# A change to a kernel

A Trainium2 kernel in raw Bass. Each change is traced through the code before it is run; then its result is given, and at the end why.

## The inputs

From the reference program:

~~~python
D_MODEL = 1024
BATCH = 1
SEQ = 512
DEPTH = 2
N_MIXERS = 2
EPS = 1e-6
Q_BLOCK = 128
NEG_INF = -1e30
MEM_LEN = 256
XATTN_HEADS = 4
XATTN_WIDTH = D_MODEL // 4
XATTN_HEAD_DIM = XATTN_WIDTH // XATTN_HEADS
TOKEN_MIX_WIDTH = D_MODEL - XATTN_WIDTH
QK_NOPE_DIM = 64
QK_ROPE_DIM = 32
QK_HEAD_DIM = QK_NOPE_DIM + QK_ROPE_DIM
V_HEAD_DIM = 64
MLA_HEADS = TOKEN_MIX_WIDTH // V_HEAD_DIM
Q_LORA_RANK = D_MODEL // 4
KV_LORA_RANK = D_MODEL // 8
MLA_IN = Q_LORA_RANK + KV_LORA_RANK + QK_ROPE_DIM
ROPE_THETA = 10000.0
POOL_WINDOWS = (2, 4, 8, 16)
POOL_GROUPS = len(POOL_WINDOWS)
POOL_GROUP_WIDTH = TOKEN_MIX_WIDTH // POOL_GROUPS
N_EXPERT_GROUPS = 4
EXPERTS_PER_GROUP = 8
N_EXPERTS = N_EXPERT_GROUPS * EXPERTS_PER_GROUP
TOP_K = 2
D_EXPERT = D_MODEL // 4
kernel_name = 'hybrid_mla_pool_memxattn_hmoe'
_drawn_inputs = setup_inputs
def setup_inputs(seed: int = 0) -> dict:
    key = jax.random.key(seed)
    ks = iter(jax.random.split(key, 32))
    f32 = jnp.float32
    n_mla = (DEPTH + 1) // 2
    n_pool = DEPTH // 2
    def w(shape, fan_in):
        return jax.random.normal(next(ks), shape, f32) * (fan_in ** -0.5)
    def gain(shape, s=0.05):
        return 1.0 + s * jax.random.normal(next(ks), shape, f32)
    x = jax.random.normal(next(ks), (BATCH, SEQ, D_MODEL), f32)
    mem = jax.random.normal(next(ks), (BATCH, MEM_LEN, D_MODEL), f32)
    offset = jax.random.randint(next(ks), (BATCH, 1), 0, 4096, dtype=jnp.int32)
    positions = (offset + jnp.arange(SEQ, dtype=jnp.int32)[None, :]).astype(jnp.int32)
    return {
        'x': x,
        'mem': mem,
        'positions': positions,
        'g_mix': gain((DEPTH, D_MODEL)),
        'w_in_mla': w((n_mla, D_MODEL, MLA_IN + XATTN_WIDTH), D_MODEL),
        'g_q_lat': gain((n_mla, Q_LORA_RANK)),
        'w_uq': w((n_mla, Q_LORA_RANK, MLA_HEADS * QK_HEAD_DIM), Q_LORA_RANK),
        'g_kv_lat': gain((n_mla, KV_LORA_RANK)),
        'w_ukv': w((n_mla, KV_LORA_RANK, MLA_HEADS * (QK_NOPE_DIM + V_HEAD_DIM)), KV_LORA_RANK),
        'w_in_pool': w((n_pool, D_MODEL, TOKEN_MIX_WIDTH + XATTN_WIDTH), D_MODEL),
        'w_pool_mix': w((n_pool, POOL_GROUPS, POOL_GROUP_WIDTH, POOL_GROUP_WIDTH), POOL_GROUP_WIDTH),
        'pool_scale': gain((n_pool, TOKEN_MIX_WIDTH), 0.1),
        'g_mem': gain((D_MODEL,)),
        'w_mem_kv': w((D_MODEL, 2 * XATTN_WIDTH), D_MODEL),
        'w_o': w((DEPTH, D_MODEL, D_MODEL), D_MODEL),
        'g_ffn': gain((DEPTH, D_MODEL)),
        'w_router_group': w((DEPTH, D_MODEL, N_EXPERT_GROUPS), D_MODEL),
        'b_router_group': 0.01 * jax.random.normal(next(ks), (DEPTH, N_EXPERT_GROUPS), f32),
        'w_router_expert': w((DEPTH, D_MODEL, N_EXPERTS), D_MODEL),
        'b_router_expert': 0.01 * jax.random.normal(next(ks), (DEPTH, N_EXPERTS), f32),
        'w_expert_gate': w((DEPTH, N_EXPERTS, D_MODEL, D_EXPERT), D_MODEL),
        'w_expert_up': w((DEPTH, N_EXPERTS, D_MODEL, D_EXPERT), D_MODEL),
        'w_expert_down': w((DEPTH, N_EXPERTS, D_EXPERT, D_MODEL), D_EXPERT),
        'g_final': gain((D_MODEL,)),
    }
def setup_inputs(seed=0):
    import zlib
    import numpy as np
    out = dict(_drawn_inputs(seed))
    spreads = {}
    factors = {'b_router_group': 6.074, 'g_mem': 3.908}
    for name, (base, spread) in spreads.items():
        noise = np.random.default_rng([zlib.crc32(name.encode()), seed]).standard_normal(out[name].shape)
        drawn = base * np.exp(spread * noise) if base else spread * noise
        out[name] = __import__('jax').numpy.asarray(drawn.astype(out[name].dtype))
    for name, factor in factors.items():
        out[name] = (out[name] * factor).astype(out[name].dtype)
    return out
~~~

## The kernel

This version passes the check below. Parts that the changes do not touch are left out, as marked.

~~~python
from contextlib import ExitStack
import numpy as np
import concourse.bass as bass
from concourse import mybir
F32 = mybir.dt.float32
F32R = mybir.dt.float32r
BF16 = mybir.dt.bfloat16
I32 = mybir.dt.int32
ALU = mybir.AluOpType
ACT = mybir.ActivationFunctionType
AX = mybir.AxisListType
P = 128
EPS = 1e-6
# ... lines 14 to 16 left out
XHEADS = 4
# ... lines 18 to 20 left out
RING = 4
NO_TOKEN = 1 << 20
def program(nc, x, mem, positions, g_mix, w_in_mla, g_q_lat, w_uq, g_kv_lat, w_ukv, w_in_pool, w_pool_mix,
            pool_scale, g_mem, w_mem_kv, w_o, g_ffn, w_router_group, b_router_group, w_router_expert,
            b_router_expert, w_expert_gate, w_expert_up, w_expert_down, g_final, out):
    S, D = x.shape[1:]
    M = mem.shape[1]
    NT, MT, KD = S // P, M // P, D // P
    QR, KVR = g_q_lat.shape[1], g_kv_lat.shape[1]
    XW = w_mem_kv.shape[1] // 2
    XD = XW // XHEADS
    MW = D - XW
    ROPE = w_in_mla.shape[2] - QR - KVR - XW
    HALF = ROPE // 2
    VD = 64
    NOPE = 64
    H = MW // VD
    QKD = NOPE + ROPE
    ZW = w_in_mla.shape[2]
    ZA = QR + KVR + ROPE
    KQ = QR // P
# ... lines 42 to 44 left out
    NR = GROUPS + E
# ... lines 46 to 53 left out
    with ExitStack() as ctx:
# ... lines 55 to 61 left out
        def sem(name):
            if name not in sems:
                sems[name] = ctx.enter_context(nc.semaphore(name))
            return sems[name]
# ... lines 66 to 68 left out
        X = sb("X", [P, NT, D])
        XN = sb("XN", [P, NT, D])
        HT = sb("HT", [P, KD * S])
        WIN = sb("WIN", [P, KD * D])
        WE = sb("WE", [P, RING, 3 * KD * FE])
        T = sb("T", [P, 5376])
        MK = sb("MK", [P, XW // P, M])
        MV = sb("MV", [P, MT, XW])
        WR = sb("WR", [P, KD, NR])
        ident = sb("ident", [P, P])
        identb = sb("identb", [P, P], BF16)
        causal = sb("causal", [P, P], BF16)
        before = sb("before", [P, P], BF16)
# ... lines 82 to 93 left out
        GN = sb("GN", [P, 3, KD])
# ... lines 95 to 97 left out
        stat = sb("stat", [P, 64])
        wtok = sb("wtok", [P, 2, NT])
        def view(base, at, *shape):
            n = int(np.prod(shape))
            v = base[:, at:at + n]
            if len(shape) == 2:
                v = v.rearrange("p (a b) -> p a b", a=shape[0])
            if len(shape) == 3:
                v = v.rearrange("p (a b c) -> p a b c", a=shape[0], b=shape[1])
            return v
# ... lines 108 to 115 stand in the diff
        ZS = view(WIN, KD * ZW, NT, ZW)
        w_q = view(WEflat, RB, KQ, H * QKD)
        w_kv = view(WEflat, RB + 2304, H * 2 * VD)
        QLT = view(WEflat, RB + 3840, KQ, S)
        KVT = view(WEflat, RB + 4864, S)
        TBL = view(WEflat, RB + 5376, S)
# ... lines 122 to 137 left out
        tbl_tok = view(T, 512, NT, P)
# ... lines 139 to 155 left out
        YS = view(T, 2 * D, 2, D)
        SG = view(T, 4 * D, 2, FE)
        AT = over("T", 4 * D + 2 * FE, "hidden_T", [P, 2, 2, KF * SLOTS], F32R)
        GU = 2 * KD * FE
        GU_HI = over("WIN", 0, "gate_up_hi", [P, 2, GU], F32R)
# ... lines 161 to 167 stand in the diff
        LS = view(T, 256, NT, GROUPS)
# ... lines 169 to 183 left out
        def bank(i, *shape):
            v = banks[i][:, :]
            if shape:
                v = v[:, 0:int(np.prod(shape))].rearrange("p (a b) -> p a b", a=shape[0])
            return v
        def wide(ap, *shape):
            return ap.to_broadcast(list(shape))
        def wait(eng, name, count):
            if not isinstance(count, int) or count > 0:
                eng.wait_ge(sem(name), count)
        def feat(w):
# ... lines 195 to 201 stand in the diff
                          "y_full", "ys_act", "ys_dve"]
# ... lines 203 to 220 stand in the diff
                    sp.dma_start(WE[:, u, j * KD * FE:(j + 1) * KD * FE], src).then_inc(sem(f"gu_in_{u}"), 16)
            def load_down(l, u, e):
# ... lines 223 to 229 stand in the diff
                sp.dma_start(WR[:, :, 0:GROUPS], w_router_group[l].rearrange("(p k) n -> p k n", p=P))\
                    .then_inc(sem("wr_in"), 16)
                sp.dma_start(WR[:, :, GROUPS:], w_router_expert[l].rearrange("(p k) n -> p k n", p=P))\
                    .then_inc(sem("wr_in"), 16)
                if l == 0:
                    sp.wait_ge(sem("mixed"), H)
                else:
                    sp.wait_ge(sem("d_full"), 2 * len(WINDOWS))
                sp.dma_start(gain, row(g_ffn[l]).to_broadcast([P, D])).then_inc(sem("gain_in"), 16)
                for t in range(NT):
                    sp.wait_ge(sem("xn"), TILES[2 * l + 2] + t + 1)
                    if t == 0:
                        for u in range(1, RING):
                            load_gate_up(l, u, u)
                            if u + 1 < RING:
                                load_down(l, u, u)
                    sp.dma_start(xn_dram[l][t * P:(t + 1) * P, :], XN[:, t, :]).then_inc(sem("xn_out"), 16)
                sp.wait_ge(sem("slot_scattered"), 16 * 2 * NT * (l + 1))
                sp.dma_start(SIDX[0:SLOTS, :].rearrange("s (r e) -> s r e", r=ROUNDS),
                             slot_dram[l].rearrange("(r s e) a -> s r (e a)", r=ROUNDS, s=SLOTS))\
                    .then_inc(sem("sidx_in"), 16)
                def load_ahead(u, e):
                    sp.wait_ge(sem("gu_full"), e + 1 if isinstance(e, int) else sp.snap(e + 1))
                    load_gate_up(l, u, e + RING if isinstance(e, int) else sp.snap(e + RING))
# ... lines 254 to 274 left out
                for t in range(NT):
# ... lines 276 to 278 left out
                    if l == 0 and t == NT - 1:
                        sp.dma_start(w_pool.rearrange("p k n -> p (k n)"), feat(w_in_pool[0]))\
                            .then_inc(sem("w_pool_in"), 16)
                        sp.dma_start(w_mix[0:HW].rearrange("p (g c) n -> p g c n", c=2),
                                     w_pool_mix[0].rearrange("g (c p) n -> p g c n", c=2)).then_inc(sem("w_mix_in"), 16)
# ... lines 284 to 290 stand in the diff
            sp.wait_ge(sem("out_done"), 16 * NT)
        @block.gpsimd
        def _(pool):
            steps = [0]
            def link(ins):
                steps[0] += 1
# ... lines 297 to 303 stand in the diff
                pool.dma_start(posi, positions[0].rearrange("(t p) -> p t", p=P)).then_inc(sem("small_in"), 16)
                for l in range(2):
                    pool.dma_start(bias_r[:, l, 0:GROUPS], row(b_router_group[l]).to_broadcast([P, GROUPS]))\
                        .then_inc(sem("small_in"), 16)
                    pool.dma_start(bias_r[:, l, GROUPS:], row(b_router_expert[l]).to_broadcast([P, E]))\
# ... lines 309 to 320 left out
            pool.memset(stat[:, 48:49], 0.0).then_inc(sem("constants"), 1)
# ... lines 322 to 338 left out
            pool.wait_ge(sem("z_key"), NT)
# ... lines 340 to 343 left out
            def head_weights(s, h, used):
                if used is not None:
                    pool.wait_ge(sem("k_full"), used)
                src = w_q[:, :, bass.ds(h * QKD, QKD)]
                pool.tensor_copy(wqh[s][:, :, 0:QKD], src).then_inc(sem("wh_ready"), 1)
# ... lines 349 to 354 left out
            pool.wait_ge(sem("w_qkv_in"), 32)
# ... lines 356 to 371 left out
            for l in range(2):
# ... lines 373 to 380 left out
                pool.wait_ge(sem("router_full"), l + 1)
# ... lines 382 to 438 left out
                pool.sem_inc(sem("moe_done"), 1)
# ... lines 440 to 482 stand in the diff
                XP, XPT = (XP0, XPT0) if l == 0 else (XP1, XPT1)
                def exponentials(h):
                    p = h % 2
                    act.wait_ge(sem("x_max"), 2 * XHEADS * l + 2 * h + 2)
                    if h >= 2:
                        act.wait_ge(sem("xp_T"), MT * (XHEADS * l + h - 1))
                        act.wait_ge(sem("x_inv"), XHEADS * l + h - 1)
                    for t in range(NT):
                        s = bank(2 * p + t // 2)[:, (t % 2) * M:(t % 2 + 1) * M]
                        act.activation(XP[p][:, t, :], s, ACT.Exp, bias=stat[:, 24 + 4 * p + t:25 + 4 * p + t],
                                       accum_out=stat[:, 32 + 4 * p + t:33 + 4 * p + t]).then_inc(sem("x_exp"), 1)
# ... lines 494 to 497 left out
                for h in range(XHEADS):
                    act.wait_ge(sem("xp_T"), MT * (XHEADS * l + h) + 1)
                    if h >= 1:
                        act.wait_ge(sem("xo_full"), XHEADS * l + h)
                    act.activation(XPT[:, 0, :], bank(4), ACT.Copy).then_inc(sem("xpt_act"), 1)
                    if h + 2 < XHEADS:
                        exponentials(h + 2)
            def mix_turned(l):
                for k in range(0, KD, 2):
                    act.wait_ge(sem("mixT_full"), KD * l + k + 1)
                    act.activation(hT[:, k, :], bank(0), ACT.Copy).then_inc(sem("mixT_act"), 1)
            def head_nope(s, h):
                wait(act, "scores_full", 3 * h)
                act.wait_ge(sem("q_full"), h + 1)
                act.activation(qT[s][0:NOPE, :], bank(4)[0:NOPE, :], ACT.Copy).then_inc(sem("q_nope"), 1)
                act.wait_ge(sem("k_full"), h + 1)
                act.activation(kT[s][0:NOPE, :], bank(5)[0:NOPE, :], ACT.Copy).then_inc(sem("k_nope"), 1)
            SLOT_OF = [(1, 0, 0), (2, 0, 128), (1, 128, 384), (0, 0, 768)]
            def head_exp(p, h):
# ... lines 517 to 519 left out
                for t in range(NT):
                    b, at, to = SLOT_OF[t]
                    n = (t + 1) * P
                    act.wait_ge(sem("row_max"), 4 * h + (2, 3, 2, 4)[t])
                    act.activation(PR[p][:, to:to + n], bank(b)[:, at:at + n], ACT.Exp, bias=stat[:, 16 + t:17 + t],
                                   accum_out=stat[:, 32 + 4 * p + t:33 + 4 * p + t]).then_inc(sem("probs"), 1)
            def head_pt(t, h):
                act.wait_ge(sem("p_T"), 4 * h + t + 1)
                wait(act, "o_done", 4 * h + t - 1)
                act.activation(PT[:, PT_AT[t]:PT_AT[t] + (t + 1) * P], bank(7)[:, 0:(t + 1) * P], ACT.Copy)\
# ... lines 530 to 546 stand in the diff
                    .then_inc(sem("lat_squares"), 1)
                act.wait_ge(sem("lat_squares"), 2 * t + 1)
                act.activation(PR[0][:, 0:KVR], ZS[:, t, QR:QR + KVR], ACT.Square, accum_out=stat[:, 28 + t:29 + t])\
                    .then_inc(sem("lat_squares"), 1)
# ... lines 551 to 556 stand in the diff
            act.wait_ge(sem("lat_T"), 3)
            act.activation(KVT, bank(2), ACT.Copy, scale=gkv[:, 0:1]).then_inc(sem("lat_ready"), 1)
            for t in range(NT):
                act.wait_ge(sem("v_full"), 2 * t + 1)
                act.activation(V[:, t, 0:MW // 2], bank(0)[:, 0:MW // 2], ACT.Copy).then_inc(sem("v_act"), 1)
            cross_attention(0)
            act.wait_ge(sem("xo_full"), XHEADS)
# ... lines 564 to 584 left out
            def experts(l):
# ... lines 586 to 592 left out
                def split_down(u, e, lap):
# ... lines 594 to 596 left out
                    for k in range(KF):
                        act.activation(DOWN_HI[:, b, k * D:(k + 1) * D], WE[:, u, GU + k * D:GU + (k + 1) * D],
                                       ACT.Copy).then_inc(sem("down_hi"), 1)
# ... lines 600 to 604 left out
                def rows_hi(u, e):
# ... lines 606 to 608 left out
                    act.activation(XGT[:, b, 0, :], bank(b), ACT.Copy).then_inc(sem("x_hi"), 1)
# ... lines 610 to 667 left out
            for t in range(NT):
                act.wait_ge(sem("zp_full"), 2 * t + 1)
                act.activation(U[:, t, 0:512], bank(2 + 2 * (t % 2)), ACT.Copy).then_inc(sem("u_act"), 1)
            act.wait_ge(sem("qcT_full1"), 1)
            act.activation(QCT1[:, 0, :], bank(0), ACT.Copy).then_inc(sem("qct_act"), 1)
# ... lines 673 to 684 left out
        def _(dve):
            steps = [0]
            def link(ins):
# ... lines 688 to 722 stand in the diff
                XPT = XPT0 if l == 0 else XPT1
                def maxima(h):
                    p = h % 2
                    if h >= 2:
                        dve.wait_ge(sem("x_exp"), NT * (XHEADS * l + h - 1))
                    for j in range(2):
                        dve.wait_ge(sem("xs_full"), 2 * XHEADS * l + 2 * h + j + 1)
# ... lines 730 to 734 left out
                for h in range(XHEADS):
                    p = h % 2
                    dve.wait_ge(sem("x_exp"), NT * (XHEADS * l + h + 1))
# ... lines 738 to 741 left out
                    dve.wait_ge(sem("xp_T"), MT * (XHEADS * l + h) + 2)
                    if h >= 1:
                        dve.wait_ge(sem("xo_full"), XHEADS * l + h)
                    dve.tensor_copy(XPT[:, 1, :], bank(5)).then_inc(sem("xpt_dve"), 1)
                    dve.wait_ge(sem("x_inv"), XHEADS * l + h + 1)
                    dve.wait_ge(sem("xo_full"), XHEADS * l + h + 1)
                    r = stat[:, 40 + 4 * p:44 + 4 * p].rearrange("p (t a) -> p t a", a=1)
                    dve.tensor_tensor(XN[:, :, MW + h * XD:MW + (h + 1) * XD], bank(6 + p, NT, XD),
                                      wide(r, P, NT, XD), ALU.mult).then_inc(sem("xmix"), 1)
            def mix_turned(l):
                for k in range(1, KD, 2):
                    dve.wait_ge(sem("mixT_full"), KD * l + k + 1)
                    dve.tensor_copy(hT[:, k, :], bank(1)).then_inc(sem("mixT_dve"), 1)
            def residual(l):
                for t in range(NT):
                    for j in range(2):
# ... lines 758 to 763 stand in the diff
                    dve.wait_ge(sem("constants"), 4)
                logits = bank(6, NT, NR)
                b = bias_r[:, l, :].rearrange("p (a n) -> p a n", a=1)
                link(dve.tensor_tensor(LG, logits, wide(b, P, NT, NR), ALU.add))
# ... lines 768 to 791 left out
                dve.tensor_reduce(small[:, 0:4], SEL, AX.X, ALU.max).then_inc(sem("second"), 1)
# ... lines 793 to 802 left out
                dve.tensor_tensor(AB, A1, A2, ALU.add).then_inc(sem("assigned"), 1)
# ... lines 804 to 837 left out
            def experts(l):
# ... lines 839 to 860 left out
                def rows_out(u, e, turn):
# ... lines 862 to 864 left out
                    dve.tensor_copy(YS[0:SLOTS, b, D // 2:], bank(7)[0:SLOTS, :]).then_inc(sem("ys_dve"), 1)
# ... lines 866 to 898 left out
                for t in range(NT):
                    dve.wait_ge(sem(f"yl_in_{t}"), 32 * (l + 1))
                    for j in range(2):
                        ins = dve.scalar_tensor_tensor(
                            out=X[:, t, :], in0=YL[t][:, j, :], scalar=wtok[:, j, t:t + 1],
                            in1=X[:, t, :], op0=ALU.mult, op1=ALU.add)
# ... lines 905 to 910 stand in the diff
                return (dve.tensor_tensor(a[lo, :], src[hi, :], TBL[hi, :], ALU.mult),
# ... lines 912 to 920 stand in the diff
            c3 = float(np.float32(two_pi - c1 - c2))
# ... lines 922 to 946 left out
            sin = trig[:, 1, :].rearrange("p (t i) -> p t i", t=NT)
# ... lines 948 to 958 stand in the diff
            dve.tensor_scalar(stat[:, 24:28], stat[:, 24:28], 1.0 / QR, EPS, ALU.mult, ALU.add).then_inc(sem("lat_var"), 1)
            dve.tensor_scalar(stat[:, 28:32], stat[:, 28:32], 1.0 / KVR, EPS, ALU.mult, ALU.add).then_inc(sem("lat_var"), 1)
            dve.wait_ge(sem("lat_root"), 1)
            link(dve.reciprocal(stat[:, 40:48], stat[:, 32:40]))
            link(dve.tensor_scalar(stat[:, 40:44], stat[:, 40:44], QSCALE, None, ALU.mult))
            for t in range(NT):
# ... lines 965 to 970 stand in the diff
            dve.wait_ge(sem("lat_T"), 6)
            for s in range(2):
                for ins in rope(bank(5), kT[s], qT[s]):
                    link(ins)
                ins = dve.tensor_tensor(kT[s][NOPE:QKD, :], kT[s][NOPE:QKD, :], qT[s][NOPE:QKD, :], ALU.add)
# ... lines 976 to 991 left out
            SLOT_OF = [(1, 0, 1), (2, 0, 2), (1, 128, 1), (0, 0, 3)]
# ... lines 993 to 1004 left out
            def head_out(p, h, col):
                dve.wait_ge(sem("probs"), 4 * h + 4)
                dve.reciprocal(stat[:, 40:44], stat[:, 32 + 4 * p:36 + 4 * p]).then_inc(sem("inv_sum"), 1)
# ... lines 1008 to 1033 left out
            head_pt(2, H - 1)
# ... lines 1035 to 1045 stand in the diff
                dve.wait_ge(sem("zp_full"), 2 * t + 2)
                dve.tensor_copy(U[:, t, 512:MW], b[:, 0:MW - 512]).then_inc(sem("u_dve"), 1)
                dve.tensor_scalar(QC[:, t, :], b[:, MW - 512:512], XSCALE, None, ALU.mult).then_inc(sem("u_dve"), 1)
# ... lines 1049 to 1052 left out
            for g, w in enumerate(WINDOWS):
                dve.scalar_tensor_tensor(out=band0[:, g, :], in0=ramp[:, g, :], scalar=float(w), in1=band0[:, g, :],
                                         op0=ALU.mult, op1=ALU.mult).then_inc(sem("band_scaled"), 1)
            dve.wait_ge(sem("band_scaled"), len(WINDOWS))
            for g, w in enumerate(WINDOWS):
                for m, n in ((band, P), (band0, 16)):
                    dve.scalar_tensor_tensor(out=m[:, g, 0:n], in0=ident[:, 0:n], scalar=-float(w), in1=m[:, g, 0:n],
                                             op0=ALU.mult, op1=ALU.add).then_inc(sem("bands_ready"), 1)
# ... lines 1061 to 1065 left out
            for t in range(NT):
                for j in range(2):
                    dve.wait_ge(sem("y_pool"), 2 * t + j + 1)
                    c = slice(j * MW // 2, (j + 1) * MW // 2)
                    dve.tensor_tensor(XN[:, t, c], bank(2 + 2 * (t % 2) + j)[:, 0:MW // 2], scale_b[:, c], ALU.mult)\
                        .then_inc(sem("pool_mixed"), 1)
# ... lines 1072 to 1085 stand in the diff
                    for t in range(NORM_TILES[n]):
                        if k == 0:
# ... lines 1088 to 1093 stand in the diff
                for t in range(NT):
                    for j, (a, b) in enumerate(splits):
                        free(t, j)
                        for k in range(KD):
                            if t == 0 and j == 0:
                                wait_turned(n, k)
                            ins = pe.matmul(bank(banks_of(t, j))[:, 0:b - a], hT[:, k, t * P:(t + 1) * P],
                                            w[:, k, a:b], start=(k == 0), stop=(k == KD - 1))
                        ins.then_inc(sem(full), 1)
            def cross_attention(l):
                QCT = QCT0 if l == 0 else QCT1
                XP, XPT = (XP0, XPT0) if l == 0 else (XP1, XPT1)
                def scores(h):
                    at = slice((h % 2) * XD, (h % 2 + 1) * XD)
                    if h >= 2:
                        pe.wait_ge(sem("x_exp"), NT * XHEADS * l + NT * (h - 1))
# ... lines 1110 to 1116 left out
                for h in range(XHEADS):
                    p = h % 2
                    pe.wait_ge(sem("x_exp"), NT * XHEADS * l + NT * (h + 1))
                    for c in range(MT):
                        if h >= 1:
                            pe.wait_ge(sem("xpt_act" if c == 0 else "xpt_dve"), XHEADS * l + h)
# ... lines 1123 to 1128 left out
                    pe.wait_ge(sem("xpt_act"), XHEADS * l + h + 1)
                    pe.wait_ge(sem("xpt_dve"), XHEADS * l + h + 1)
                    if h >= 2:
                        pe.wait_ge(sem("xmix"), XHEADS * l + h - 1)
# ... lines 1133 to 1137 left out
            def output_projection(l):
                pe.wait_ge(sem("xmix"), XHEADS * l + XHEADS)
# ... lines 1140 to 1145 left out
                pe.wait_ge(sem("w_out_in"), 16 * (l + 1))
                for t in range(NT):
                    for j in range(2):
                        n = 2 * t + j
                        if n >= 4:
                            pe.wait_ge(sem("o_added"), 2 * NT * l + n - 3)
                        for k in range(KD):
                            if n == 0:
                                pe.wait_ge(sem("mixT_act" if k % 2 == 0 else "mixT_dve"), KD // 2 * l + k // 2 + 1)
                            ins = pe.matmul(bank(2 + n % 4), hT[:, k, t * P:(t + 1) * P],
# ... lines 1156 to 1169 stand in the diff
                        ins = pe.matmul(banks[7][:, t * E:(t + 1) * E], (before if s == t else onesb)[:, :], AB[:, s, :],
                                        start=(s == 0), stop=(s == min(t, NT - 1)))
                ins.then_inc(sem("ranks_full"), 1)
            def experts(l):
# ... lines 1174 to 1242 left out
                with pe.If(rounds > 0):
                    with pe.Fori(0, rounds) as r:
                        with pe.Fori(0, E // RING) as q:
                            for u in range(RING):
# ... lines 1247 to 1250 left out
                                hidden_T(u, e)
# ... lines 1252 to 1260 stand in the diff
                                    start=(k == 0), stop=(k == KD - 1))
                ins.then_inc(sem("mk_full"), 1)
            for c in range(MT):
                for k in range(KD):
# ... lines 1265 to 1286 stand in the diff
                ins.then_inc(sem("lat_T"), 1)
            for b, at in ((2, QR), (3, ZA), (4, ZA + P)):
                for t in range(NT):
                    ins = pe.transpose(bank(b)[:, t * P:(t + 1) * P], ZS[:, t, at:at + P], ident[:, :])
# ... lines 1291 to 1296 left out
            pe.wait_ge(sem("w_qkv_in"), 32)
# ... lines 1298 to 1310 left out
            pe.wait_ge(sem("xmix"), XHEADS)
# ... lines 1312 to 1377 left out
            head_step(1, H - 1, None, H - 2, (H - 2) * VD)
# ... lines 1379 to 1385 stand in the diff
            pe.wait_ge(sem("w_pool_in"), 16)
# ... lines 1387 to 1389 left out
            project(3, w_pool, ((0, 512), (512, D)), lambda t, j: 2 + 2 * (t % 2) + j, "zp_full", zp_free)
# ... lines 1391 to 1397 left out
            for j in range(2 * len(WINDOWS)):
# ... lines 1399 to 1401 left out
                for t in range(NT):
                    lhs = U[:, t, j * HW:(j + 1) * HW]
                    if t == 0:
                        pe.matmul(b[:, 0:16], lhs, band0[:, g, :], start=True, stop=False, skip_group_check=True)
                        pe.matmul(b[:, 16:HALO], lhs, band[:, g, 16:HALO], start=False, stop=False,
                                  skip_group_check=True)
# ... lines 1408 to 1427 left out
            pe.wait_ge(sem("qct_dve"), 1)
# ... lines 1429 to 1435 stand in the diff
        'w_pool_mix', 'pool_scale', 'g_mem', 'w_mem_kv', 'w_o', 'g_ffn', 'w_router_group', 'b_router_group',
        'w_router_expert', 'b_router_expert', 'w_expert_gate', 'w_expert_up', 'w_expert_down', 'g_final']
# ... lines 1438 to 1453 left out
~~~

## The check

Each version is built for the chip and then run in the instruction-level simulator with its race detector on. The run must end, and the outputs must be finite and agree with the reference within bounds. A version can fail by a data race, a semaphore race, a deadlock, NaN or inf, wrong values, a read of memory that it has not written, or a refusal by the build. The simulator fills memory that was never written with NaN and refuses most reads of bytes that still belong to an earlier tile.

## Change 1, to the kernel above

~~~diff
--- before.py
+++ after.py
@@ -108,8 +108,8 @@
         hT = view(HT, 0, KD, S)
         WEflat = WE[:, :, :].rearrange("p r n -> p (r n)")
         RB = 3 * KD * FE
-        memhT = view(HT, 0, KD, M)
-        MEM = view(HT, KD * M, MT, D)
+        MEM = view(WEflat, 0, MT, D)
+        memhT = view(WEflat, MT * D, KD, M)
         w_mkv = view(WEflat, 2 * RB, KD, 2 * XW)
         w_out = view(WEflat, 2 * RB + KD * 2 * XW, KD, D)
         w_mla = view(WIN, 0, KD, ZW)
@@ -161,7 +161,7 @@
         DOWN_HI = over("XN", 0, "down_hi", [P, 2, KF * D], F32R)
         W_LO = [over("WE", u * RB, f"weights_lo_{u}", [P, RB], F32R) for u in range(RING)]
         CHUNK = 2 * KD * FE // 4
-        YL = [view(HT, 0, 2, D), view(HT, 2 * D, 2, D), XN[:, 0:2, :], XN[:, 2:4, :]]
+        YL = [view(HT, 0, 2, D), view(HT, 2 * D, 2, D), view(T, 0, 2, D), view(T, 2 * D, 2, D)]
         gain = view(T, 4352, D)
         gfin = view(WIN, 0, D)
         LG = view(T, 0, NT, NR)
@@ -195,7 +195,7 @@
             return w.rearrange("(p k) n -> p (k n)", p=P)
         def row(v):
             return v.rearrange("(a n) -> a n", a=1)
-        TILES = [0] + [MT + NT * n for n in range(5)]
+        TILES = [0, NT] + [MT + NT * n for n in range(1, 5)]
         expert_counts = [f"{name}_{u}" for name in ("gu_in", "down_in") for u in range(RING)]
         expert_counts += ["gidx_set", "sidx_set", "xg_full", "x_hi", "x_lo", "gu_hi",
                           "gu_lo", "down_hi", "down_lo", "gu_full", "sg_ready", "a_ready", "at_full", "a_hi", "a_lo",
@@ -203,18 +203,18 @@
         block = ctx.enter_context(nc.Block())
         @block.sync
         def _(sp):
+            for t in range(NT):
+                sp.dma_start(X[:, t, :], x[0, t * P:(t + 1) * P, :]).then_inc(sem(f"x_in_{t}"), 16)
+            sp.dma_start(w_mla.rearrange("p k n -> p (k n)"), feat(w_in_mla[0])).then_inc(sem("w_mla_in"), 16)
+            for t in range(MT):
+                sp.dma_start(MEM[:, t, :], mem[0, t * P:(t + 1) * P, :]).then_inc(sem("mem_in"), 16)
+            sp.dma_start(w_mkv.rearrange("p k n -> p (k n)"), feat(w_mem_kv)).then_inc(sem("w_mkv_in"), 16)
+            sp.dma_start(w_kv, w_ukv[0]).then_inc(sem("w_qkv_in"), 16)
+            sp.dma_start(w_q.rearrange("p k n -> p (k n)"), feat(w_uq[0])).then_inc(sem("w_qkv_in"), 16)
+            sp.dma_start(w_out.rearrange("p k n -> p (k n)"), feat(w_o[0])).then_inc(sem("w_out_in"), 16)
             sp.wait_ge(sem("inv_ready"), 1)
             for l in range(2):
                 sp.dma_start(slot_dram[l].rearrange("(p n) a -> p (n a)", p=P), INV).then_inc(sem("slot_cleared"), 16)
-            for t in range(MT):
-                sp.dma_start(MEM[:, t, :], mem[0, t * P:(t + 1) * P, :]).then_inc(sem("mem_in"), 16)
-            sp.dma_start(w_mkv.rearrange("p k n -> p (k n)"), feat(w_mem_kv)).then_inc(sem("w_mkv_in"), 16)
-            for t in range(NT):
-                sp.dma_start(X[:, t, :], x[0, t * P:(t + 1) * P, :]).then_inc(sem("x_in"), 16)
-            sp.dma_start(w_mla.rearrange("p k n -> p (k n)"), feat(w_in_mla[0])).then_inc(sem("w_mla_in"), 16)
-            sp.dma_start(w_kv, w_ukv[0]).then_inc(sem("w_qkv_in"), 16)
-            sp.dma_start(w_q.rearrange("p k n -> p (k n)"), feat(w_uq[0])).then_inc(sem("w_qkv_in"), 16)
-            sp.dma_start(w_out.rearrange("p k n -> p (k n)"), feat(w_o[0])).then_inc(sem("w_out_in"), 16)
             def load_gate_up(l, u, e):
                 for j, w in enumerate((w_expert_gate, w_expert_up)):
                     src = w[l, bass.ds(e, 1)].rearrange("a (p k) n -> p (a k n)", p=P)
@@ -223,7 +223,9 @@
                 src = w_expert_down[l, bass.ds(e, 1)].rearrange("a (p k) n -> p (a k n)", p=P)
                 sp.dma_start(WE[:, u, GU:], src).then_inc(sem(f"down_in_{u}"), 16)
             for l in range(2):
-                if l == 1:
+                if l == 0:
+                    sp.wait_ge(sem("mv_full"), MT)
+                else:
                     sp.wait_ge(sem("moe_done"), 1)
                 load_gate_up(l, 0, 0)
                 load_down(l, 0, 0)
@@ -284,7 +286,7 @@
                         sp.dma_start(scale_b, row(pool_scale[0]).to_broadcast([P, MW])).then_inc(sem("w_mix_in"), 16)
                         sp.dma_start(w_out.rearrange("p k n -> p (k n)"), feat(w_o[1])).then_inc(sem("w_out_in"), 16)
                 if l == 1:
-                    sp.dma_start(gfin, row(g_final).to_broadcast([P, D])).then_inc(sem("gfin_in"), 16)
+                    sp.dma_start(gfin, row(g_final).to_broadcast([P, D])).then_inc(sem("gain_in"), 16)
             for t in range(NT):
                 sp.wait_ge(sem("fin"), t + 1)
                 sp.dma_start(out[0, t * P:(t + 1) * P, :], XN[:, t, :]).then_inc(sem("out_done"), 16)
@@ -297,7 +299,7 @@
                 ins.then_inc(sem("pool_step"), 1)
                 pool.wait_ge(sem("pool_step"), steps[0])
             def small_loads():
-                for j, g in enumerate((g_mem, g_mix[0], g_mix[1])):
+                for j, g in enumerate((g_mix[0], g_mem, g_mix[1])):
                     pool.dma_start(GN[:, j, :], g.rearrange("(p k) -> p k", p=P)).then_inc(sem("small_in"), 16)
                 pool.dma_start(gq[:, :], g_q_lat[0].rearrange("(p k) -> p k", p=P)).then_inc(sem("small_in"), 16)
                 pool.dma_start(gkv[:, :], g_kv_lat[0].rearrange("(p k) -> p k", p=P)).then_inc(sem("small_in"), 16)
@@ -440,43 +442,43 @@
                 if l == 0:
                     pool.wait_ge(sem("moe_done"), 1)
                     band_matrices()
-        NORM_TILES = [MT] + [NT] * 5
+        NORM_TILES = [NT, MT] + [NT] * 4
         def norm_source(n):
-            return MEM if n == 0 else X
+            return MEM if n == 1 else X
         def wait_tile(eng, n, t):
             if n == 0:
+                eng.wait_ge(sem(f"x_in_{t}"), 16)
+            elif n == 1:
                 eng.wait_ge(sem("mem_in"), 16 * MT)
-            elif n == 1:
-                eng.wait_ge(sem("x_in"), 16 * NT)
             elif n % 2 == 0:
                 eng.wait_ge(sem("o_added"), 2 * NT * (n // 2 - 1) + 2 * t + 2)
             else:
                 eng.wait_ge(sem("x_moe"), NT * (n // 2 - 1) + t + 1)
         def ht_of(n):
-            return memhT if n == 0 else hT
+            return memhT if n == 1 else hT
         def chunk(w, c):
             return w.rearrange("p (j n) -> p j n", j=2)[:, :, c * CHUNK // 2:(c + 1) * CHUNK // 2]
         @block.scalar
         def _(act):
             def norm_squares(n):
-                nt = NORM_TILES[n]
                 src = norm_source(n)
-                for t in range(nt):
+                for t in range(NORM_TILES[n]):
                     wait_tile(act, n, t)
-                    if n in (2, 4) and t == 0:
+                    if t == 0 and n == 1:
+                        act.wait_ge(sem("tok_T"), KD)
+                    if t == 0 and n in (2, 4):
                         act.wait_ge(sem("mixT_full"), KD * (n // 2))
-                    to = T[:, t * D:(t + 1) * D] if n in (3, 5) else XN[:, t, :]
-                    act.activation(to, src[:, t, :], ACT.Square, accum_out=stat[:, t:t + 1])\
+                    act.activation(XN[:, t, :], src[:, t, :], ACT.Square, accum_out=stat[:, t:t + 1])\
                         .then_inc(sem("squares"), 1)
-                act.wait_ge(sem("var"), n + 1)
-                act.activation(stat[:, 8:8 + nt], stat[:, 4:4 + nt], ACT.Sqrt).then_inc(sem("root"), 1)
+                    act.wait_ge(sem("var"), TILES[n] + t + 1)
+                    act.activation(stat[:, 8 + t:9 + t], stat[:, 4 + t:5 + t], ACT.Sqrt).then_inc(sem("root"), 1)
             def norm_turned(n):
                 width = NORM_TILES[n] * P
                 for k in range(0, KD, 2):
                     act.wait_ge(sem("tok_T"), KD * n + k + 1)
                     if k == 0:
                         act.wait_ge(sem("small_in"), 16 * 10)
-                    g = 1.0 if n in (2, 4) else GN[:, (n + 1) // 2, k:k + 1]
+                    g = 1.0 if n in (2, 4) else GN[:, n if n < 2 else 2, k:k + 1]
                     act.activation(ht_of(n)[:, k, :], bank(0)[:, 0:width], ACT.Copy, scale=g)\
                         .then_inc(sem("hT_act"), 1)
             def cross_attention(l):
@@ -530,17 +532,13 @@
                     .then_inc(sem("pt_act"), 1)
             norm_squares(0)
             norm_turned(0)
-            act.wait_ge(sem("mk_full"), 1)
-            act.activation(MK[:, 0, :], bank(2)[:, 0:M], ACT.Copy).then_inc(sem("mem_ready"), 1)
-            act.wait_ge(sem("mk_full"), 2)
-            act.activation(MK[:, 1, :], bank(3)[:, 0:M], ACT.Copy).then_inc(sem("mem_ready"), 1)
             act.wait_ge(sem("rang_ready"), 1)
             act.activation(trig, rang, ACT.Sin).then_inc(sem("trig_ready"), 1)
             norm_squares(1)
-            norm_turned(1)
             for t in range(NT):
                 act.wait_ge(sem("z_full"), 2 * t + 1)
                 act.activation(ZS[:, t, 0:ZA], bank(2 + 2 * (t % 2))[:, 0:ZA], ACT.Copy).then_inc(sem("z_key"), 1)
+            norm_turned(1)
             for t in range(NT):
                 act.wait_ge(sem("z_key"), t + 1)
                 act.activation(PR[0][:, 0:QR], ZS[:, t, 0:QR], ACT.Square, accum_out=stat[:, 24 + t:25 + t])\
@@ -551,6 +549,9 @@
                 act.wait_ge(sem("lat_squares"), 2 * t + 2)
             act.wait_ge(sem("lat_var"), 2)
             act.activation(stat[:, 32:40], stat[:, 24:32], ACT.Sqrt).then_inc(sem("lat_root"), 1)
+            for m in range(XW // P):
+                act.wait_ge(sem("mk_full"), m + 1)
+                act.activation(MK[:, m, :], bank(2 + m)[:, 0:M], ACT.Copy).then_inc(sem("mem_ready"), 1)
             for k in range(KQ):
                 act.wait_ge(sem("lat_T"), k + 1)
                 act.activation(QLT[:, k, :], bank(k), ACT.Copy, scale=gq[:, k:k + 1]).then_inc(sem("lat_ready"), 1)
@@ -688,35 +689,31 @@
                 steps[0] += 1
                 ins.then_inc(sem("dve_step"), 1)
                 dve.wait_ge(sem("dve_step"), steps[0])
+            def norm_tile(n, t):
+                dve.wait_ge(sem("squares"), TILES[n] + t + 1)
+                dve.tensor_scalar(stat[:, 4 + t:5 + t], stat[:, t:t + 1], 1.0 / D, EPS, ALU.mult, ALU.add)\
+                    .then_inc(sem("var"), 1)
+                dve.wait_ge(sem("root"), TILES[n] + t + 1)
+                r = stat[:, 12 + t:13 + t]
+                link(dve.reciprocal(r, stat[:, 8 + t:9 + t]))
+                if n in (2, 4, 5):
+                    if t == 0:
+                        dve.wait_ge(sem("gain_in"), 16 * (n - n // 2 - n // 4))
+                    g, done = (gfin, "fin") if n == 5 else (gain, "xn")
+                    dve.scalar_tensor_tensor(out=XN[:, t, :], in0=X[:, t, :], scalar=r, in1=g, op0=ALU.mult,
+                                             op1=ALU.mult).then_inc(sem(done), 1)
+                else:
+                    dve.tensor_scalar(XN[:, t, :], norm_source(n)[:, t, :], r, None, ALU.mult).then_inc(sem("xn"), 1)
             def norm_scale(n):
-                nt = NORM_TILES[n]
-                src = norm_source(n)
-                dve.wait_ge(sem("squares"), TILES[n] + nt)
-                dve.tensor_scalar(stat[:, 4:4 + nt], stat[:, 0:nt], 1.0 / D, EPS, ALU.mult, ALU.add)\
-                    .then_inc(sem("var"), 1)
-                dve.wait_ge(sem("root"), n + 1)
-                link(dve.reciprocal(stat[:, 12:12 + nt], stat[:, 8:8 + nt]))
-                if n == 5:
-                    dve.wait_ge(sem("gfin_in"), 16)
-                if n in (2, 4):
-                    dve.wait_ge(sem("gain_in"), 16 * (n // 2))
-                for t in range(nt):
-                    if n == 5:
-                        dve.scalar_tensor_tensor(out=XN[:, t, :], in0=X[:, t, :], scalar=stat[:, 12 + t:13 + t],
-                                                 in1=gfin, op0=ALU.mult, op1=ALU.mult).then_inc(sem("fin"), 1)
-                    elif n in (2, 4):
-                        dve.scalar_tensor_tensor(out=XN[:, t, :], in0=X[:, t, :], scalar=stat[:, 12 + t:13 + t],
-                                                 in1=gain, op0=ALU.mult, op1=ALU.mult).then_inc(sem("xn"), 1)
-                    else:
-                        dve.tensor_scalar(XN[:, t, :], src[:, t, :], stat[:, 12 + t:13 + t], None, ALU.mult)\
-                            .then_inc(sem("xn"), 1)
+                for t in range(NORM_TILES[n]):
+                    norm_tile(n, t)
             def norm_turned(n):
                 width = NORM_TILES[n] * P
                 for k in range(1, KD, 2):
                     dve.wait_ge(sem("tok_T"), KD * n + k + 1)
                     if k == 1:
                         dve.wait_ge(sem("small_in"), 16 * 10)
-                    g = 1.0 if n in (2, 4) else GN[:, (n + 1) // 2, k:k + 1]
+                    g = 1.0 if n in (2, 4) else GN[:, n if n < 2 else 2, k:k + 1]
                     dve.tensor_scalar(ht_of(n)[:, k, :], bank(1)[:, 0:width], g, None, ALU.mult)\
                         .then_inc(sem("hT_dve"), 1)
             def cross_attention(l):
@@ -758,6 +755,7 @@
                         dve.wait_ge(sem("o_full"), 2 * NT * l + 2 * t + j + 1)
                         part = X[:, t, j * 512:(j + 1) * 512]
                         dve.tensor_tensor(part, bank(2 + (2 * t + j) % 4), part, ALU.add).then_inc(sem("o_added"), 1)
+                    norm_tile(2 * l + 2, t)
             def router(l):
                 dve.wait_ge(sem("router_full"), l + 1)
                 if l == 0:
@@ -905,6 +903,9 @@
                         if j == 0:
                             link(ins)
                     ins.then_inc(sem("x_moe"), 1)
+                    if t >= 1:
+                        norm_tile(2 * l + 3, t - 1)
+                norm_tile(2 * l + 3, NT - 1)
             def rope(src, dst, scratch):
                 lo, hi = slice(NOPE, QKD), slice(QKD, P)
                 a = scratch
@@ -912,9 +913,6 @@
                         dve.tensor_tensor(dst[lo, :], src[lo, :], TBL[lo, :], ALU.mult))
             norm_scale(0)
             norm_turned(0)
-            for c in range(MT):
-                dve.wait_ge(sem("mv_full"), c + 1)
-                dve.tensor_copy(MV[:, c, :], bank(4 + c)[:, 0:XW]).then_inc(sem("mv_ready"), 1)
             two_pi = 2 * np.pi
             c1 = 6.28125
             c2 = float(np.float32(np.round((two_pi - c1) * 2 ** 21) / 2 ** 21))
@@ -948,11 +946,11 @@
             for at, src, s in ((NOPE, cos, 1.0), (NOPE + HALF, cos, 1.0), (QKD, sin, -1.0), (QKD + HALF, sin, 1.0)):
                 dve.tensor_scalar(tbl_tok[:, :, at:at + HALF], src, s, None, ALU.mult).then_inc(sem("tbl_ready"), 1)
             norm_scale(1)
-            norm_turned(1)
             for t in range(NT):
                 dve.wait_ge(sem("z_full"), 2 * t + 2)
                 dve.tensor_scalar(ZS[:, t, ZA:ZW], bank(3 + 2 * (t % 2))[:, 0:XW], XSCALE, None, ALU.mult)\
                     .then_inc(sem("z_xq"), 1)
+            norm_turned(1)
             dve.wait_ge(sem("tblT_full"), 1)
             link(dve.tensor_copy(TBL[NOPE:P, :], bank(7)[NOPE:P, :]))
             dve.wait_ge(sem("lat_squares"), 2 * NT)
@@ -965,6 +963,9 @@
                 for a, b, c in ((0, QR, 40), (QR, QR + KVR, 44)):
                     dve.tensor_scalar(ZS[:, t, a:b], ZS[:, t, a:b], stat[:, c + t:c + t + 1], None, ALU.mult)\
                         .then_inc(sem("lat_normed"), 1)
+            for c in range(MT):
+                dve.wait_ge(sem("mv_full"), c + 1)
+                dve.tensor_copy(MV[:, c, :], bank(4 + c)[:, 0:XW]).then_inc(sem("mv_ready"), 1)
             for m in range(2):
                 dve.wait_ge(sem("lat_T"), 4 + m)
                 dve.tensor_copy(QCT0[:, m, :], bank(3 + m)).then_inc(sem("qct0"), 1)
@@ -1035,11 +1036,9 @@
             head_out(1, H - 1, (H - 1) * VD)
             mix_turned(0)
             residual(0)
-            norm_scale(2)
             norm_turned(2)
             router(0)
             experts(0)
-            norm_scale(3)
             norm_turned(3)
             for t in range(NT):
                 b = bank(3 + 2 * (t % 2))
@@ -1072,14 +1071,14 @@
             cross_attention(1)
             mix_turned(1)
             residual(1)
-            norm_scale(4)
             norm_turned(4)
             router(1)
             experts(1)
-            norm_scale(5)
         @block.tensor
         def _(pe):
-            def norm_turned(n):
+            def norm_turned(n, between=None):
+                if between is not None:
+                    pe.wait_ge(sem("wr_in"), 16 * n)
                 for k in range(KD):
                     if k >= 2:
                         pe.wait_ge(sem("hT_act" if k % 2 == 0 else "hT_dve"), KD // 2 * n + k // 2)
@@ -1088,6 +1087,8 @@
                             pe.wait_ge(sem("xn"), TILES[n] + t + 1)
                         ins = pe.transpose(bank(k % 2)[:, t * P:(t + 1) * P], XN[:, t, k:D:KD], ident[:, :])
                     ins.then_inc(sem("tok_T"), 1)
+                    if between is not None and k >= 1:
+                        between(k - 1)
             def wait_turned(n, k):
                 pe.wait_ge(sem("hT_act" if k % 2 == 0 else "hT_dve"), KD // 2 * n + k // 2 + 1)
             def project(n, w, splits, banks_of, full, free):
@@ -1156,14 +1157,15 @@
                                             w_out[:, k, j * 512:(j + 1) * 512], start=(k == 0), stop=(k == KD - 1))
                         ins.then_inc(sem("o_full"), 1)
             def router(l):
-                pe.wait_ge(sem("wr_in"), 32 * (l + 1))
-                for t in range(NT):
-                    for k in range(KD):
-                        if t == 0:
-                            wait_turned(2 * l + 2, k)
+                n = 2 * l + 2
+                def logits(k):
+                    wait_turned(n, k)
+                    for t in range(NT):
                         ins = pe.matmul(bank(6)[:, t * NR:(t + 1) * NR], hT[:, k, t * P:(t + 1) * P], WR[:, k, :],
-                                        start=(k == 0), stop=(k == KD - 1))
-                ins.then_inc(sem("router_full"), 1)
+                                        start=(k == 0 and t == 0), stop=(k == KD - 1), skip_group_check=True)
+                    return ins
+                norm_turned(n, logits)
+                logits(KD - 1).then_inc(sem("router_full"), 1)
                 pe.wait_ge(sem("assigned"), l + 1)
                 for t in range(NT + 1):
                     for s in range(min(t + 1, NT)):
@@ -1252,9 +1254,21 @@
                                 down(u, e)
             pe.wait_ge(sem("constants"), 1)
             norm_turned(0)
+            pe.wait_ge(sem("w_mla_in"), 16)
+            def z_free(t, j):
+                if t >= 2:
+                    pe.wait_ge(sem("z_key" if j == 0 else "z_xq"), t - 1)
+            project(0, w_mla, ((0, ZA), (ZA, ZW)), lambda t, j: 2 + 2 * (t % 2) + j, "z_full", z_free)
+            norm_turned(1)
+            pe.wait_ge(sem("tbl_ready"), 4)
+            for t in range(NT):
+                ins = pe.transpose(bank(7)[:, t * P:(t + 1) * P], tbl_tok[:, t, :], ident[:, :])
+            ins.then_inc(sem("tblT_full"), 1)
             for k in range(KD):
-                wait_turned(0, k)
+                wait_turned(1, k)
             pe.wait_ge(sem("w_mkv_in"), 16)
+            pe.wait_ge(sem("z_key"), NT)
+            pe.wait_ge(sem("z_xq"), NT)
             for m in range(XW // P):
                 for k in range(KD):
                     ins = pe.matmul(bank(2 + m)[:, 0:M], w_mkv[:, k, m * P:(m + 1) * P], memhT[:, k, :],
@@ -1265,22 +1279,9 @@
                     ins = pe.matmul(bank(4 + c)[:, 0:XW], memhT[:, k, c * P:(c + 1) * P], w_mkv[:, k, XW:],
                                     start=(k == 0), stop=(k == KD - 1))
                 ins.then_inc(sem("mv_full"), 1)
-            pe.wait_ge(sem("tbl_ready"), 4)
-            for t in range(NT):
-                ins = pe.transpose(bank(7)[:, t * P:(t + 1) * P], tbl_tok[:, t, :], ident[:, :])
-            ins.then_inc(sem("tblT_full"), 1)
-            norm_turned(1)
-            pe.wait_ge(sem("w_mla_in"), 16)
-            def z_free(t, j):
-                if t == 0:
-                    pe.wait_ge(sem("mem_ready"), 2)
-                    pe.wait_ge(sem("mv_ready"), 2)
-                if t >= 2:
-                    pe.wait_ge(sem("z_key" if j == 0 else "z_xq"), t - 1)
-            project(1, w_mla, ((0, ZA), (ZA, ZW)), lambda t, j: 2 + 2 * (t % 2) + j, "z_full", z_free)
-            pe.wait_ge(sem("z_key"), NT)
-            pe.wait_ge(sem("z_xq"), NT)
             pe.wait_ge(sem("lat_normed"), 2 * NT)
+            pe.wait_ge(sem("mem_ready"), 2)
+            pe.wait_ge(sem("mv_ready"), 2)
             for k in range(KQ):
                 for t in range(NT):
                     ins = pe.transpose(bank(k)[:, t * P:(t + 1) * P], ZS[:, t, k:QR:KQ], ident[:, :])
@@ -1379,7 +1380,6 @@
             head_step(0, None, None, H - 1, (H - 1) * VD)
             pe.wait_ge(sem("mixed"), H)
             output_projection(0)
-            norm_turned(2)
             router(0)
             experts(0)
             norm_turned(3)
@@ -1429,7 +1429,6 @@
             pe.wait_ge(sem("pool_mixed"), 2 * NT)
             cross_attention(1)
             output_projection(1)
-            norm_turned(4)
             router(1)
             experts(1)
 _INS = ['x', 'mem', 'positions', 'g_mix', 'w_in_mla', 'g_q_lat', 'w_uq', 'g_kv_lat', 'w_ukv', 'w_in_pool',
~~~

### Trace

1. The diff, hunk by hunk.
- MEM and memhT move from HT to WE slot 0.
- YL[2] and YL[3] move from XN to T 0:4096.
- TILES is reordered for norms 0 (x) and 1 (mem).
- The sync queue loads x first, on `x_in_{t}`, then w_mla, mem and the rest. The INV stores come after.
- Layer 0's first expert load waits on `mv_full`.
- g_final now increments `gain_in` instead of `gfin_in`.
- GN columns are permuted.
- The helper functions swap n=0 and n=1. Act squares always go to XN, with per-tile `var` and `root`.
- Act's mk copies move after `lat_root`.
- DVE gets `norm_tile`, called inside residual and inside the final loop of experts. The mv copies move after `lat_normed`.
- PE gets the `between` callback, router logits with k outermost in bank 6, and the order norm 0, project, norm 1, table, mk/mv, latents.

2. Space in WE. RB = 3*8*256 = 6144. MEM takes 0:2048 and memhT takes 2048:4096, both below RB. w_kv, w_q, QLT, KVT and TBL start at RB. w_mkv is 12288:16384 and w_out is 16384:24576. Does `load_gate_up(0, 0, 0)` overwrite memhT early? It follows `sp.wait_ge(sem("mv_full"), MT)`. The second mv increment rides the last matmul that reads memhT, and the mk matmuls precede it on PE, where matmuls complete in order. The MEM reads by Act and DVE lead to `squares` and `xn`, which PE waited for. Covered.

3. Counts. TILES = [0, 4, 6, 10, 14, 18]. `squares`, `var` and `root` each rise once per tile: norm 0 ends at 4, norm 1 at 6, norm 2 at 10, and norm 5 at 22. `xn` rises to 18 after norm 4, while norm 5 uses `fin`. SP waits `TILES[2]+1` = 7 for its first xn_out, which is norm 2 tile 0. These agree.

4. XN and stat between norms 0 and 1. Act's first square of norm 1 overwrites XN[:,0] after `tok_T` >= 8, when all norm 0 transposes are done. stat[:,0] was read by DVE before `xn`, which lies upstream of that same count. Ordered.

5. Start-up cycle? PE project tile 2 waits `z_key` >= 1. Act reaches z_key after Sin and norm_squares(1), which need `rang_ready` and DVE's norm_scale(1). Neither needs PE beyond norm 0's transposes. PE norm 1 then needs `xn` 5 and 6, and its k=2 needs hT_act 5, which Act gives after the z copies. The z copies need only z_full, already emitted. No cycle appears.

6. Banks 2 to 5 for mk and mv: PE waits `z_key` and `z_xq` at NT first. The latent transposes then wait `mem_ready` 2 and `mv_ready` 2. Act gives mem_ready after `lat_root`, and DVE gives mv_ready after lat_normed; neither depends on the latent transposes. Banks 0 and 1 are released by wait_turned(1, k) over all k. Fine.

7. Gains. GN columns are g_mix[0], g_mem, g_mix[1]. The index `n if n < 2 else 2` gives 0, 1 and, for n=3, 2. Correct.

8. Router. At k=0, t=0, start=True clears the bank's written bits and writes columns 0:36. At k=0, t=1, start=False meets clear bits in 36:72 and overwrites. At k=1 every slice accumulates. This is the Trainium skill's PSUM page idiom of one first_mm per bank with disjoint columns. `wr_in` is awaited at 16*n: 32 for n=2 and 64 for n=4, the old numbers. logits(k-1) runs after transpose k, and wait_turned(n, k-1) needs only transposes already issued. Bank 6's last attention use is read before `mixed` reaches H in layer 0 and before `xmix` in layer 1, and PE waits for both. Sound.

9. Residual interleave, n=2. DVE adds both halves of tile t, then waits `squares` 6+t+1. Act waits `o_added` 2t+2 and mixT_full 8, both reachable. In the projection, of the residual's work PE waits only on earlier adds. No deadlock.

10. The gain wait: `dve.wait_ge(sem("gain_in"), 16 * (n - n // 2 - n // 4))`.
- n=2: 2-1-0 = 1, so 16.
- n=4: 4-2-1 = 1, so 16.
- n=5: 5-2-1 = 2, so 32.
The increments are the g_ffn[0] load (16), the g_ffn[1] load (32) and the gfin load (48). Is the count cleared between layers? The old wait `16 * (n // 2)` asked 32 at n=4 in passing code, so it accumulates, and expert_counts as printed does not list gain_in. So the layer 1 wait is met by the layer 0 load.

11. Does anything else order the layer 1 gain DMA before DVE's read? SP issues it after `d_full` >= 8, and its only completion signal is gain_in. SP's later work waits on `xn`, which comes from DVE, so that runs the wrong way. PE's `wr_in` 64 belongs to other DMAs. The Trainium skill's DMA page says an earlier DMA's completion is not implied by issue order; its full increment shows it. The write to T[:, 4352:5376] and DVE's read in norm_tile(4, 0..3) are therefore unordered. The DMA may well land first in time, since attention lies between, but no edge records this.

12. The same applies to gfin: norm_tile(5, 0) waits 32, reachable with the two g_ffn loads alone, and reads WIN 0:1024 while the g_final DMA has no awaited completion. This load is issued near the final loop, so even in time the gap is smaller.

13. Remaining: YL in T 0:4096 overlaps YS and LG. The waits before those loads and the band_matrices buffers are in omitted lines, so no claim is made. XN is now free of YL, so norm 3 and 5 squares after `x_moe` meet DOWN_HI, whose readers come before the expert results are combined.

14. Weighing. The early reordering holds through layer 0. The first fault met is norm 4's read of `gain` guarded by a count one load too low, followed by the same shortfall for gfin. Both are missing edges on every schedule, which a race detector should report even where the values would come out right. Wrong values would be the secondary form. The forecast is a data race.

Verdict before the run: it fails with a data race (chance of passing: 4 in 100).

### Result

The version failed with a data race.

~~~text
RaceCondition: Single-core race (core 0)
WRITE(WE) without proper synchronization with prior op READ(WE) which is PE instruction #697, but this WRITE is only synchronized with PE instructions through #680. The current op is SDMA packets on HWDGE queue of SP (qSPDynamicHW) engines 0,1,2,3,4,5,6,7,8,9,10,11,12,13,14,15 (#24 on engine 0).
Prior Instruction I-5777 :  PE Matmult wait:S[o_added]>=1 out=[dt.float32@bank2_set:[[512, 128], [1, 512]]] in=[dt.float32@WE_set+16384:[[24576, 128], [1, 512]], dt.float32@HT_set+256:[[4096, 128], [1, 128]]] start_tensor_calc=True stop_tensor_calc=False tile_size=(128, 128) tile_position=(0, 0) 
Current Instruction I-88 :  SP DMACopy out=[dt.float32@WE_set+16384:[[24576, 128], [1, 2048]]] in=[dt.float32@in_w_expert_down_dram_set+524288:[[2048, 128], [1, 2048]]] queue=qSPDynamicHW mode=Copy oob_is_err=True cce_op=AluOpType.bypass single_packet=False ant_dge_precooked=True  update:S[down_in_2]+=16
~~~

## Trying a fix

The message names an SP DMA of layer 0's `load_down(l, 2, 2)` writing WE from column 16384 (2*RB + GU = 12288 + 4096), while PE #697, an output projection matmul, still reads `w_out`, which starts at that column. The write is ordered only behind PE #680. SP issues the loads for slots 1 to 3 after `xn` reaches TILES[2] + 1 = 7. In the old code that count followed every `o_added`; `norm_tile(2 * l + 2, t)` inside `residual` now raises it after tile 0 alone, with three tiles still to project. A repair must wait for all 2*NT `o_full` increments of the layer. That keeps the interleaved norm, and slots 2 and 3 need it in both layers. A second ordering slip is printed: steps 10 to 12 found `gain_in` asked for 16 and 32 at n=4 and n=5, where 32 and 48 are due.

~~~diff
--- before.py
+++ after.py
@@ -242,4 +242,5 @@
                     sp.wait_ge(sem("xn"), TILES[2 * l + 2] + t + 1)
                     if t == 0:
+                        sp.wait_ge(sem("o_full"), 2 * NT * (l + 1))
                         for u in range(1, RING):
                             load_gate_up(l, u, u)
@@ -699,5 +700,5 @@
                 if n in (2, 4, 5):
                     if t == 0:
-                        dve.wait_ge(sem("gain_in"), 16 * (n - n // 2 - n // 4))
+                        dve.wait_ge(sem("gain_in"), 16 * (n - n // 2))
                     g, done = (gfin, "fin") if n == 5 else (gain, "xn")
                     dve.scalar_tensor_tensor(out=XN[:, t, :], in0=X[:, t, :], scalar=r, in1=g, op0=ALU.mult,
~~~

`o_full` reaches 8 and 16 with the last matmul of each projection, so no read of `w_out` remains when the slots are filled. PE needs only `o_added` there, which DVE gives without SP, so no cycle forms. The gain counts become 16, 32 and 48, each reached by loads issued beforehand. The remaining risk is a hidden overlap of the moved YL tiles in T with left-out scratch or band buffers; a pass is still the likelier end. Chance of passing: 77 in 100.

The patched version passed the check.

The run confirms both hunks together, on the simulator and not on a chip; neither was tested alone. The patch cures the fault and keeps the per-tile norm, but it also holds slot 1's load and the `xn_out` stores of tiles 0 to 2. Slots 2 and 3 could instead load after the loop over t, where the last `xn` of the norm already implies every `o_full`; so a repair need not wait on `o_full` itself, as the text before the patch says it must. The forecast's "which DVE gives without SP" is false: after tile 0, `o_added` needs SP's `gain_in` load, issued before the new wait. "PE needs only `o_added` there" is false too: the projection also waits for `xmix`, for the `mixT` copies and for `w_out_in`, and that last one is an SP load, also issued before the new wait.

## Why change 1 failed

The rule comes from the code and the message: a weight buffer may be overwritten only by a write that is synchronized with its last read, here through a count that implies that read. Before the change, `norm_scale(2)` ran after the whole `residual(0)`, so the first `xn` of that norm proved all of the projection's reads. A chip would be exposed too, since nothing orders DMA and matmul; whether bytes would be lost is not run.

The trace in hindsight. The outcome was reached by a wrong cause. Step 14 decided it, and this part of it is false: "The early reordering holds through layer 0. The first fault met is norm 4's read". The first reported fault is in layer 0, on `w_out`. Step 3 computed `xn` 7 but followed only the `xn_out` store, and step 2 placed `w_out` at 16384:24576 but tested slot 0 alone.

The `gain_in` shortfall of steps 10 to 12 stands by the code. The patched version waits for 16, 32 and 48. No run showed that fault: the first stopped earlier, and the patched version mends both at once.

Step 12's timing remark and step 13's DOWN_HI claim rest on left-out lines.

To carry over. When a producer's increments move earlier by being interleaved per tile, list every consumer that waits on any of those counts, and check what else the old, later increment had implied, such as the last read of a weight buffer the consumer overwrites.
